# A change to a kernel

A Trainium2 kernel in Tile. Each change is traced through the code before it is run; then its result is given, and at the end why.

## The inputs

From the reference program:

~~~python
D_MODEL = 2048
BATCH = 1
SEQ = 512
DEPTH = 2
D_MIX = D_MODEL
CONV_W = D_MIX // 4
CONV_K = 3
SB_HEADS = 8
SB_HD = 128
SB_W = SB_HEADS * SB_HD
SB_BLOCK = 128
GLA_HEADS = 4
GLA_W = D_MIX - CONV_W - SB_W
GLA_DV = GLA_W // GLA_HEADS
GLA_DK = GLA_DV // 2
GLA_LR = 16
GLA_TAU = 16.0
GLA_CHUNK = 64
EPS = 1e-6
IN_SPLITS = (CONV_W,) * 4 + (SB_W,) * 4 + (GLA_HEADS * GLA_DK,) * 2 + (GLA_W,) * 2 + (GLA_LR,)
N_IN = sum(IN_SPLITS)
kernel_name = "hybrid_conv_stickbreak_gla_parallel"
_drawn_inputs = setup_inputs
def setup_inputs(seed: int = 0) -> dict:
    key = jax.random.key(seed)
    ks = jax.random.split(key, 12)
    f32 = jnp.float32
    n = lambda k, shape: jax.random.normal(k, shape, f32)
    x = n(ks[0], (BATCH, SEQ, D_MODEL))
    norm_g = 1.0 + 0.02 * n(ks[1], (DEPTH, D_MODEL))
    w_in = n(ks[2], (DEPTH, D_MODEL, N_IN)) * D_MODEL ** -0.5
    conv_w = n(ks[3], (DEPTH, CONV_K, CONV_W)) * CONV_K ** -0.5
    conv_b = 0.02 * n(ks[4], (DEPTH, CONV_W))
    sb_qn_g = 1.0 + 0.02 * n(ks[5], (DEPTH, SB_HD))
    sb_kn_g = 1.0 + 0.02 * n(ks[6], (DEPTH, SB_HD))
    gla_w_up = n(ks[7], (DEPTH, GLA_LR, GLA_HEADS * GLA_DK)) * GLA_LR ** -0.5
    gla_b_up = 0.02 * n(ks[8], (DEPTH, GLA_HEADS * GLA_DK))
    gla_on_g = 1.0 + 0.02 * n(ks[9], (DEPTH, GLA_DV))
    w_out = n(ks[10], (DEPTH, D_MIX, D_MODEL)) * (D_MIX ** -0.5) * 0.5
    return {"x": x, "norm_g": norm_g, "w_in": w_in, "conv_w": conv_w, "conv_b": conv_b,
            "sb_qn_g": sb_qn_g, "sb_kn_g": sb_kn_g, "gla_w_up": gla_w_up, "gla_b_up": gla_b_up,
            "gla_on_g": gla_on_g, "w_out": w_out}
def setup_inputs(seed=0):
    import zlib
    import numpy as np
    out = dict(_drawn_inputs(seed))
    spreads = {}
    factors = {'norm_g': 4.135,
     'conv_b': 26.472,
     'sb_qn_g': 35.278,
     'sb_kn_g': 35.661,
     'gla_b_up': 63.602,
     'gla_on_g': 64.0}
    for name, (base, spread) in spreads.items():
        noise = np.random.default_rng([zlib.crc32(name.encode()), seed]).standard_normal(out[name].shape)
        drawn = base * np.exp(spread * noise) if base else spread * noise
        out[name] = __import__('jax').numpy.asarray(drawn.astype(out[name].dtype))
    for name, factor in factors.items():
        out[name] = (out[name] * factor).astype(out[name].dtype)
    return out
~~~

## The kernel

This version passes the check below. Parts that the changes do not touch are left out, as marked.

~~~python
import concourse.bass as bass
import concourse.tile as tile
from concourse import bass_isa, mybir
from concourse._compat import with_exitstack
F32 = mybir.dt.float32
F16 = mybir.dt.float16
BF16 = mybir.dt.bfloat16
I32 = mybir.dt.int32
U8 = mybir.dt.uint8
AF = mybir.ActivationFunctionType
ALU = mybir.AluOpType
AX = mybir.AxisListType
LNEXP = "natural_log_exp_and_others"
PSUM = bass.MemoryType.PSUM
DRAM = bass.MemoryType.DRAM
P = 128
EPS = 1e-6
TAU = 16.0
XBITS = 8.0
RED = bass_isa.ReduceOp
CV_H, CV_B, CV_C, CV_G = 0, 512, 1024, 1536
SB_Q, SB_K, SB_V, SB_G = 2048, 3072, 4096, 5120
GL_Q, GL_K, GL_V, GL_G, GL_LR = 6144, 6400, 6656, 7168, 7680
QUICK = ((3, 4, 6), (3, 4, 5, 6))
CHUNKS = ((((3, 0), (2, 512)), (3, 2)), (((0, 0), (1, 128)), (0, 1)))
@with_exitstack
def hybrid_trunk(ctx, tc, x, norm_g, w_in, conv_w, conv_b, sb_qn_g, sb_kn_g,
                 gla_w_up, gla_b_up, gla_on_g, w_out, out):
    nc = tc.nc
    V, S, G, T = nc.vector, nc.scalar, nc.gpsimd, nc.tensor
    depth, D = norm_g.shape
    seq = x.shape[1]
    KT = D // P
    NT = seq // P
    HK = KT // 2
    GW = 256
    LR = 16
    GX = GW + LR
    NG = D // GW
    const = ctx.enter_context(tc.tile_pool(name="const", bufs=1))
    stage = ctx.enter_context(tc.tile_pool(name="stage", bufs=2))
    wpool = ctx.enter_context(tc.tile_pool(name="wpool", bufs=3))
    big = ctx.enter_context(tc.tile_pool(name="big", bufs=4))
    work = ctx.enter_context(tc.tile_pool(name="work", bufs=2))
    small = ctx.enter_context(tc.tile_pool(name="small", bufs=2))
    psp = ctx.enter_context(tc.tile_pool(name="psp", bufs=3, space=PSUM))
    psz = ctx.enter_context(tc.tile_pool(name="psz", bufs=2, space=PSUM))
    psm = ctx.enter_context(tc.tile_pool(name="psm", bufs=1, space=PSUM))
    dram = ctx.enter_context(tc.tile_pool(name="dram", bufs=1, space=DRAM))
    uid = [0]
    def nm(s):
        uid[0] += 1
        return f"{s}_{uid[0]}"
    def sm(n, tag, bufs=None):
        return small.tile([P, n], F32, tag=tag, name=nm(tag), bufs=bufs)
    def wk(shape, tag, bufs=None, dt=F32):
        return work.tile(shape, dt, tag=tag, name=nm(tag), bufs=bufs)
    def newbig(tag, shape, dt):
        return big.tile(shape, dt, tag="big", name=nm(tag))
    def bank(pool, tag):
        return pool.tile([P, 512], F32, tag=tag, name=nm("ps" + tag))
    def bank2():
        return psz.tile([P, 2, 512], F32, tag="z", name=nm("psz"))
    S.preload_act_table_set(LNEXP)
    xin = x.rearrange("b s d -> (b s) d")
    xs = dram.tile([seq, D], F32, tag="xs", name="xs")
    xt = [newbig("x", [P, 2, D], F32) for _ in range(2)]
    def xload(t):
        nc.sync.dma_start(xt[t // 2][:, t % 2, :], xin[t * P:(t + 1) * P, :])
    grow = wk([4, D // 4], "e")
    nc.sync.dma_start(grow, norm_g[0].rearrange("(r c) -> r c", r=4))
    ngr = const.tile([P, depth, KT], F32, tag="ngr", name="ngr")
    S.dma_start(ngr, norm_g.rearrange("l (p k) -> p l k", k=KT))
    xload(0)
    order = tc.manual_schedule(engines={mybir.EngineType.DVE, mybir.EngineType.Activation})
    order.__enter__()
    ones = const.tile([P, 1], F32, tag="ones", name="ones")
    V.memset(ones, 1.0)
    epst = const.tile([P, 1], F32, tag="epst", name="epst")
# ... lines 80 to 88 left out
    ident = const.tile([P, P], F32, tag="ident", name="ident")
    V.tensor_scalar(ident, colno, pno, None, ALU.is_equal)
    LEV = [64, 32, 16, 8, 4, 2, 1, 0]
    masks = const.tile([P, len(LEV), P], U8, tag="masks", name="masks")
    def make_masks():
        bits = wk([P, 2, P], "e", dt=I32)
        V.tensor_copy(bits[:, 0, :], colno)
        V.tensor_copy(bits[:, 1, :], pno.to_broadcast([P, P]))
        V.tensor_tensor(bits[:, 0, :], bits[:, 0, :], bits[:, 1, :], ALU.bitwise_xor)
        far = bits[:, 1, :].bitcast(F32)
        V.tensor_copy(far, bits[:, 0, :])
        V.tensor_scalar(bits[:, 1, :], bits[:, 1, :], 0x7F800000, None, ALU.bitwise_and)
        for li, h in enumerate(LEV):
            V.tensor_scalar(masks[:, li, :], far, float(h), None, ALU.is_equal)
    avg = const.tile([P, 1], F32, tag="avg", name="avg")
    G.memset(avg, 1.0 / P)
    HT = P // 2
    def gains(l):
        gb = [wk([P, D // 2], "g") for _ in range(2)]
        for h in range(2):
            S.dma_start(gb[h], norm_g[l, h * (D // 2):(h + 1) * (D // 2)].partition_broadcast(P))
        return gb
    NP = depth * (12 + 4 + 1 + 1 + 2 + 1)
# ... lines 112 to 126 left out
    par = const.tile([P, NP], F32, tag="par", name="par")
    def pcol(k, i):
        return par[:, base[k] + i:base[k] + i + 1]
    def allmax(src, n, tag):
        gm = sm(n, tag + "gm")
        G.partition_all_reduce(gm, src, P, RED.absmax)
        return gm
    def pow2(dst, m, lift, tag):
        c = sm(dst.shape[-1], tag + "pc")
        V.tensor_scalar(c, m, 2.0 ** -90, None, ALU.max)
        V.tensor_scalar(c.bitcast(I32), c.bitcast(I32), 0x7F800000, None, ALU.bitwise_and)
        V.tensor_scalar(dst, c, 2.0 ** lift, None, ALU.mult)
    def rsqrt(dst, src, scale, n, tag):
        r0 = sm(n, tag + "r0")
        S.activation(r0, src, AF.Ln, scale=scale, bias=epst)
        S.activation(r0, r0, AF.Exp, scale=-0.5)
        m = sm(n, tag + "rm")
        V.tensor_scalar(m, src, scale, EPS, ALU.mult, ALU.add)
        t = sm(n, tag + "rt")
        V.scalar_tensor_tensor(t, r0, -0.5, r0, ALU.mult, ALU.mult)
        V.tensor_tensor(t, t, m, ALU.mult)
        V.scalar_tensor_tensor(dst, t, 1.5, r0, ALU.add, ALU.mult)
    identb = const.tile([P, P], BF16, tag="identb", name="identb")
# ... lines 150 to 152 left out
    def gain_bits(i):
        S.activation(g3[:, i, :], grow, AF.Copy)
        if i < 2:
            V.tensor_tensor(grow, grow, g3[:, i, :], ALU.subtract)
    gps_ = [bank2(), bank2()]
    def spread(h):
        for a in range(2):
            r = 2 * h + a
            for i in range(3):
                T.matmul(gps_[h][:, a, :], identb[:4, r:r + 1].to_broadcast([4, P]), g3[:, i, :], start=i == 0,
                         stop=i == 2)
    def gain_copy(h):
        gb.append(wk([P, D // 2], "g"))
        S.activation(gb[h], gps_[h].rearrange("p a c -> p (a c)"), AF.Copy)
    xun = const.tile([P, depth], F32, tag="xun", name="xun")
    kg = const.tile([P, depth, P], F32, tag="kg", name="kg")
    zun = const.tile([P, depth], F32, tag="zun", name="zun")
    nzun = const.tile([P, depth], F32, tag="nzun", name="nzun")
    nbu = const.tile([P, depth, 2], F32, tag="nbu", name="nbu")
    onmax = const.tile([P, depth], F32, tag="onmax", name="onmax")
    gmx = sm(depth, "gmx")
    gain_bits(0)
    V.tensor_reduce(gmx, ngr, AX.X, ALU.max, apply_absolute_value=True)
# ... lines 176 to 186 left out
    xsc = const.tile([P, depth], F32, tag="xsc", name="xsc")
# ... lines 188 to 190 left out
    cmask = const.tile([P, P], BF16, tag="cmask", name="cmask")
    V.tensor_scalar(cmask, colno, pno, -1e30, ALU.is_ge, ALU.mult)
    after = const.tile([P, P], BF16, tag="after", name="after")
# ... lines 194 to 199 left out
            V.tensor_reduce(onmax[:, l:l + 1], pcol("on", l), AX.X, ALU.max, apply_absolute_value=True)
# ... lines 201 to 225 left out
        for gi in range(NG):
# ... lines 227 to 232 left out
    def load(i):
        with tc.high_priority():
            load_(i)
    staged, whole, peak, scales = {}, {}, {}, {}
    def junk(n):
        return wk([P, HK * GX], "junk", 1, dt=U8)[:, :n]
    def fetch(i):
        l, src, cols = specs[i]
        staged[i] = st = []
        whole[i] = stage.tile([P, KT, GX], F32, tag="st", name=nm("st"))
# ... lines 243 to 251 left out
    def wmax(i, h):
        n = sum(c[1] for c in specs[i][2])
        if h == 0:
            peak[i] = sm(2, "wm")
        S.activation(junk(HK * n).rearrange("p (k n) -> p k n", k=HK), staged[i][h][:, :, :n], AF.Square,
                     accum_out=peak[i][:, h:h + 1])
    def wscale(i):
# ... lines 259 to 276 left out
        u = sm(1, "wu", bufs=6)
        V.tensor_tensor(u, p2, mixun[l] if src is w_out else xun[:, l:l + 1], ALU.mult)
        loaded[i] = ([], u)
        scales[i] = sc
    def wpeak0(part):
        if part == 0:
            peak[0] = sm(3, "wm0")
        if part < 2:
            ks = slice(0, HK) if part == 0 else slice(HK // 2, HK)
            n = (ks.stop - ks.start) * GW
            S.activation(junk(n).rearrange("p (k n) -> p k n", n=GW), staged[0][part][:, ks, :GW], AF.Square,
                         accum_out=peak[0][:, part:part + 1])
        else:
            V.tensor_reduce(peak[0][:, 2:3], staged[0][1][:, :HK // 2, :GW], AX.XY, ALU.max,
                            apply_absolute_value=True)
    def whi0(h, q, eng):
        if q == 0:
            wh = wpool.tile([P, HK, GX], F16, tag="wh", name=nm("wh"))
            wl = wpool.tile([P, HK, GX], F16, tag="wl", name=nm("wl"))
            loaded[0][0].append((wh, wl))
        wh = loaded[0][0][h][0]
        ks = slice(q * (HK // 2), (q + 1) * (HK // 2))
        if eng is S:
            S.activation(wh[:, ks, :GW], staged[0][h][:, ks, :GW], AF.Copy, scale=scales[0])
        else:
            V.tensor_scalar(wh[:, ks, :GW], staged[0][h][:, ks, :GW], scales[0], None, ALU.mult)
    lasthi = {}
    def whi(i, h):
        n = sum(c[1] for c in specs[i][2])
        wh = wpool.tile([P, HK, GX], F16, tag="wh", name=nm("wh"))
        wl = wpool.tile([P, HK, GX], F16, tag="wl", name=nm("wl"))
        lasthi[i] = S.activation(wh[:, :, :n], staged[i][h][:, :, :n], AF.Copy, scale=scales[i])
        loaded[i][0].append((wh, wl))
    def wlo(i, h):
        n = sum(c[1] for c in specs[i][2])
        wh, wl = loaded[i][0][h]
        V.scalar_tensor_tensor(wl[:, :, :n], staged[i][h][:, :, :n], scales[i], wh[:, :, :n], ALU.mult, ALU.subtract)
    def load_(i):
        with tc.issue_after(lasthi[i - 1].ins):
            for h in range(2):
                wmax(i, h)
        wscale(i)
        if i in quick:
            wsums(i)
            return
        for h in range(2):
            whi(i, h)
            wlo(i, h)
    def wsums(i):
        sc = scales[i]
        b11, b12, b21, b22 = (whole[i][:, r::2, c * P:(c + 1) * P] for r in range(2) for c in range(2))
        room = []
        def split(b):
            if not room:
                if len(loaded[i][0]) < 6:
                    a = [wpool.tile([P, HK, GX], F16, tag=t, name=nm(t)).rearrange("p k c -> p (k c)")
                         for t in ("wh", "wl")]
                    room.extend([p_[:, n * HK * P:(n + 1) * HK * P] for p_ in a] for n in range(2))
                else:
                    room.append([wk([P, HK * P], t, dt=F16) for t in ("e", "ga")])
            h_, l_ = (a.rearrange("p (k c) -> p k c", c=P) for a in room.pop(0))
            hi = S.activation(h_, b, AF.Copy, scale=sc)
            V.scalar_tensor_tensor(l_, b, sc, h_, ALU.mult, ALU.subtract)
            loaded[i][0].append((h_, l_))
            return hi
        split(b11)
        split(b22)
        V.tensor_tensor(b22, b12, b22, ALU.add)
        V.tensor_tensor(b12, b11, b12, ALU.add)
        V.tensor_tensor(b11, b11, b22, ALU.add)
        split(b11)
        lasthi[i] = split(b22)
        split(b21)
        split(b12)
        V.tensor_tensor(b21, b11, b21, ALU.add)
        split(b21)
    def weights():
        i = cursor[0]
        cursor[0] += 1
        if i + 2 < len(specs):
            with tc.high_priority():
                fetch(i + 2)
        if i and i + 1 < len(specs):
            load(i + 1)
        return loaded.pop(i)
    fetch(0)
    for t in range(1, NT):
        xload(t)
    fetch(1)
    for dst, ap in rows:
        nc.sync.dma_start(dst, ap)
    ssq = sm(NT * NG, "ssq").rearrange("p (t g) -> p t g", g=NG)
    xscale = {}
    def xnorm(l, t):
        tot = ssq[:, t, 0:1]
        if l:
            tot = sm(1, "xtot")
            V.tensor_reduce(tot, ssq[:, t, :], AX.X, ALU.add)
        rstd = sm(1, "xrstd")
        rsqrt(rstd, tot, 1.0 / D, 1, "x")
        rs_ = sm(1, "xrs")
        V.tensor_tensor(rs_, rstd, xsc[:, l:l + 1], ALU.mult)
        xscale[t] = rs_
    def xgain(t, h):
        xv = xt[t // 2][:, t % 2, h * (D // 2):(h + 1) * (D // 2)]
        V.scalar_tensor_tensor(xv, xv, xscale[t], gb[h], ALU.mult, ALU.mult)
    xps = {}
    def xhigh(t, h, dst):
        xv = xt[t // 2][:, t % 2, :]
        xps[t, h] = ps = bank2().rearrange("p a (k c) -> p (a k) c", c=P)
        for i in range(HK):
            k = h * HK + i
            T.matmul(ps[:, i, :], xv[:, k * P:(k + 1) * P], ident, start=i % 4 == 0, stop=True, is_transpose=True,
                     skip_group_check=True)
        S.activation(dst[0][:, t, h * HK:(h + 1) * HK, :], ps, AF.Copy)
    def xlow(t, h, dst, on_pe):
        ps = xps.pop((t, h))
        xh, xl = (a[:, t, h * HK:(h + 1) * HK, :] for a in dst)
        if not on_pe:
            V.tensor_tensor(xl, ps, xh, ALU.subtract)
            return
        for i in range(0, HK, 4):
            T.matmul(ps[:, i:i + 4, :], negi, xh[:, i:i + 4, :], start=False, stop=True, skip_group_check=True)
        S.activation(xl, ps, AF.Copy)
    def xprep(l, t, dst):
        xnorm(l, t)
        for h in range(2):
            xgain(t, h)
            if t >= NT // 2:
                xhigh(t, h, dst)
                xlow(t, h, dst, False)
                continue
            xv = xt[t // 2][:, t % 2, h * (D // 2):(h + 1) * (D // 2)]
            parts = wk([P, 2, D // 2], *((("raw", 1), ("qp", 1))[h] if t else ("th", 2)), F16)
            S.activation(parts[:, 0], xv, AF.Copy)
            V.tensor_tensor(parts[:, 1], xv, parts[:, 0], ALU.subtract)
            for i in range(2):
                nc.sync.dma_start_transpose(dst[i][:, t, h * HK:(h + 1) * HK, :], parts[:, i])
    def halves(tag):
        return [newbig(tag, [P, NT, KT, P], F16) for _ in range(2)]
    mix = halves("x")
    def xsquare(t):
        S.activation(junk(D), xt[t // 2][:, t % 2, :], AF.Square, accum_out=ssq[:, t, 0:1])
# ... lines 420 to 445 left out
    xsquare(2)
    xlow(1, 0, mix, False)
    xlow(1, 1, mix, False)
    xnorm(0, 2)
    xgain(2, 0)
# ... lines 451 to 457 left out
    xgain(3, 1)
    xlow(2, 0, mix, False)
    xlow(2, 1, mix, False)
    wmax(1, 1)
    wscale(1)
    xhigh(3, 0, mix)
    xhigh(3, 1, mix)
    whi(1, 0)
    xlow(3, 0, mix, False)
    xlow(3, 1, mix, False)
    wlo(1, 0)
    whi(1, 1)
    wlo(1, 1)
    make_masks()
    order.__exit__(None, None, None)
    for l in range(depth):
        last = l == depth - 1
        xh, xl = mix
        def project_cols():
            w, u = weights()
            ps = [bank(psp, "p") for _ in range(2)]
            for h in range(2):
                wh, wl = w[h]
                for c, o in enumerate(ps):
                    cs = slice(c * P, (c + 1) * P)
                    for kk in range(HK):
                        k = h * HK + kk
                        st_ = (h == 0 and kk == 0)
                        en = (h == 1 and kk == HK - 1)
                        T.matmul(o, wh[:, kk, cs], xh[:, :, k, :], start=st_, stop=False)
                        T.matmul(o, wh[:, kk, cs], xl[:, :, k, :], start=False, stop=False)
                        T.matmul(o, wl[:, kk, cs], xh[:, :, k, :], start=False, stop=en)
            return ps, u
        def tok_mm(o, ah, al, w, t, k, n, st_, en):
            wh, wl = w[k // HK]
            kk = k % HK
            T.matmul(o, ah[:, t, k, :], wh[:, kk, :n], start=st_, stop=False, skip_group_check=True)
            T.matmul(o, ah[:, t, k, :], wl[:, kk, :n], start=False, stop=False, skip_group_check=True)
            T.matmul(o, al[:, t, k, :], wh[:, kk, :n], start=False, stop=en, skip_group_check=True)
        def project_toks(ah, al, late=()):
            w, u = weights()
            ps = [bank(psp, "p") for _ in range(2)]
            rounds = [[k for k in range(h * HK, (h + 1) * HK) if k not in late] for h in range(2)] + [list(late)]
            lastk = [q for q in rounds if q][-1][-1]
            for ks in rounds:
                for t in range(NT):
                    o = ps[t // 2][:, (t % 2) * GW:(t % 2 + 1) * GW]
                    for k in ks:
                        tok_mm(o, ah, al, w, t, k, GW, k == 0 and t % 2 == 0, k == lastk)
            return ps, u
        def msums():
            parts = [[wk([P, 2, HK, P], tag, bufs, F16) for _ in range(2)] for tag, bufs in
                     (("zw", None), ("v", None), ("th", 2))]
            parts.append([wk([P, 2, HK, P], tag, 1, F16) for tag in ("raw", "qp")])
            if last:
                room = [newbig("x", [P, 4, HK, P], F32)[:, n] for _ in range(2) for n in range(3)]
            for t in range(2):
                (h11, h12), (h21, h22), (l11, l12), (l21, l22) = (
                    (a[:, q, 0::2, :], a[:, q, 1::2, :]) for a in mix for q in (t, t + 2))
                def put(n, a):
                    hi, lo = (p_[:, t] for p_ in parts[n])
                    S.activation(hi, a, AF.Copy)
                    V.tensor_tensor(lo, a, hi, ALU.subtract)
                if last:
                    e, g, f = room[3 * t:3 * t + 3]
                else:
                    e, g, f = (wk([P, HK, P], tag) for tag in ("g", "g", "kT"))
                V.tensor_tensor(e, h21, h22, ALU.subtract)
                V.tensor_tensor(f, l21, l22, ALU.subtract)
                V.tensor_tensor(e, e, f, ALU.add)
                V.tensor_tensor(g, h11, e, ALU.subtract)
                V.tensor_tensor(g, g, l11, ALU.add)
                put(0, g)
                put(1, e)
                V.tensor_tensor(e, h12, g, ALU.subtract)
                V.tensor_tensor(e, e, l12, ALU.add)
                put(2, e)
                V.tensor_tensor(g, g, h22, ALU.subtract)
                V.tensor_tensor(g, g, l22, ALU.subtract)
                put(3, g)
            return parts
        def project_quick(sums):
            (w11, w22, wT2, wT3, w21, wt1, wT4), u = weights()
            (pa, pd), (pb, pf) = ([bk[:, n * GW:(n + 1) * GW] for n in range(2)]
                                  for bk in [bank(psp, "p") for _ in range(2)])
            a11, a12, a22 = ([a[:, 2 * r:2 * r + 2, c::2, :] for a in mix] for r, c in ((0, 0), (0, 1), (1, 1)))
            s_, a21_22, a12_s, a11_21 = sums
            def prod(o, w, a, start, stop=False):
                for t in range(2):
                    for kk in range(HK):
                        for i, (p_, q_) in enumerate(((0, 0), (0, 1), (1, 0))):
                            T.matmul(o[:, t * P:(t + 1) * P], a[p_][:, t, kk, :], w[q_][:, kk, :],
                                     start=start and t == kk == i == 0, stop=stop and kk == HK - 1 and i == 2,
                                     skip_group_check=True)
            def half(a, r, c):
                return y[:, 2 * r:2 * r + 2, c * P:(c + 1) * P], a.rearrange("p (t c) -> p t c", c=P)
            y = wk([P, NT, GW], "g")
            tmp = wk([P, 4, GW], "g")
            p1, v_, d7, u_ = (tmp[:, n, :] for n in range(4))
            prod(pa, w11, a11, True)
            S.activation(p1, pa, AF.Copy)
            prod(pf, w22, a12_s, True)
            prod(pb, wT2, s_, False)
            V.tensor_tensor(v_, pb, p1, ALU.subtract)
            prod(pd, wT3, a11_21, False)
            S.activation(d7, pd, AF.Copy)
            prod(pa, w21, a12, False)
            o, a = half(pa, 0, 0)
            S.activation(o, a, AF.Copy)
            prod(pb, wt1, a21_22, False, True)
            V.tensor_tensor(u_, pb, p1, ALU.subtract)
            o, a = half(pf, 0, 1)
            V.tensor_tensor(o, a, half(u_, 0, 1)[1], ALU.add)
            o, a = half(u_, 1, 1)
            V.tensor_tensor(o, a, half(d7, 1, 1)[1], ALU.subtract)
            yield 0, y[:, :2, :].rearrange("p a c -> p (a c)"), u
            prod(pd, wT4, a22, False, True)
            o, a = half(pd, 1, 0)
            V.tensor_tensor(o, a, half(v_, 1, 0)[1], ALU.subtract)
            yield 2, y[:, 2:, :].rearrange("p a c -> p (a c)"), u
        def project_by_token(ah, al, n):
            w, u = weights()
            ps = []
            for t in range(NT):
                o = bank(psp, "p")
                for i, (a_, part) in enumerate(((ah, 0), (al, 0), (ah, 1))):
                    for k in range(KT):
                        T.matmul(o[:, :n], a_[:, t, k, :], w[k // HK][part][:, k % HK, :n],
                                 start=i == 0 and k == 0, stop=i == 2 and k == KT - 1)
                ps.append(o)
                yield t, o, u
        def gate(ps, u, mx=None):
            g = wk([P, 2, seq], "g")
            for c in range(2):
                y = g[:, c, :]
                S.activation(y, ps[c], AF.Copy, scale=u)
                a = wk([P, seq], "ga")
                S.activation(a, y, AF.Abs)
                S.activation(a, a, AF.Exp, scale=-1.0)
                S.activation(a, a, AF.Ln, bias=1.0)
                V.scalar_tensor_tensor(a, y, 0.0, a, ALU.min, ALU.subtract)
                S.activation(a, a, AF.Exp)
                V.tensor_tensor(y, y, a, ALU.mult)
            if mx is not None:
                V.tensor_reduce(mx, g, AX.XY, ALU.max, apply_absolute_value=True)
            return g
        mix = halves("m")
        mh, ml = mix
        spare = [[mh[:, t, 4:12, :].rearrange("p k c -> p (k c)")[:, n * seq:(n + 1) * seq] for n in range(2)]
                 for t in range(NT)]
        src16, tgt16 = spare[:2], [[a.rearrange("p (t h c) -> p t h c", t=NT, h=2) for a in b] for b in spare[2:]]
        att16 = [ml[:, t, 4:12, :].rearrange("p k c -> p (k c)").rearrange("p (t h c) -> p t h c", t=NT, h=2)
                 for t in range(2)]
        for a in mh, ml:
            G.memset(a[:, :, 4:12, :], 0.0)
        pmix = sm(8, "pmix")
        split, common = set(), []
        def mixscale(j, m, tag, top=11.0):
            pow2(pmix[:, j:j + 1], m, -top, tag)
            s_ = sm(1, tag + "smix")
            V.reciprocal(s_, pmix[:, j:j + 1])
            return s_
        def mixsplit(k, y, s_, t0=0):
            y3 = y.rearrange("p (t c) -> p t c", c=P)
            ts_ = slice(t0, t0 + y3.shape[1])
            s_ = common[0] if common else s_
            split.add(k)
            S.activation(mh[:, ts_, k, :], y3, AF.Copy, scale=s_)
            V.scalar_tensor_tensor(ml[:, ts_, k, :], y3, s_, mh[:, ts_, k, :], ALU.mult, ALU.subtract)
        gv = [wk([P, 2, NT, GW], "v", dt=F16) for _ in range(2)]
        gu = sm(2, "gu")
        def split_v(v, t, o):
            S.activation(v[:, 0, t, :], o, AF.Copy, scale=2.0 ** -14)
            V.scalar_tensor_tensor(v[:, 1, t, :], o, 2.0 ** -14, v[:, 0, t, :], ALU.mult, ALU.subtract)
        for t, o, u in project_by_token(xh, xl, GW):
# ... lines 633 to 692 left out
        for p in range(2):
# ... lines 694 to 698 left out
            gsc.append(mixscale(6 + p, m, "g"))
        def split_src(e, dst, b):
            hi, lo = (dst(a) for a in src16[b])
            S.activation(hi, e, AF.Copy)
            V.tensor_tensor(lo, e, hi, ALU.subtract)
        def split_tgt(e, b):
            for hh in range(2):
                hs = slice(hh * HT, (hh + 1) * HT)
                eh = e[hs].rearrange("p (g c) -> p g c", c=HT)
                hi, lo = (a[hs, :, hh, :] for a in tgt16[b])
                S.activation(hi, eh, AF.Copy)
                V.tensor_tensor(lo, eh, hi, ALU.subtract)
        def mm3(o, sb, ss, tb, g0, g1):
            for i, (a, b) in enumerate(((0, 0), (0, 1), (1, 0))):
                T.matmul(o, src16[sb][a][:, ss], tgt16[tb][b][:, g0:g1].rearrange("p g h c -> p (g h c)"),
                         start=i == 0, stop=i == 2)
        tsl = [slice(t * P, (t + 1) * P) for t in range(NT)]
        for p in range(2):
# ... lines 717 to 722 left out
                def sides(a):
                    a4 = a.rearrange("p (b s j) -> p b s j", s=2, j=h)
                    return a4[:, :, 0, :], a4[:, :, 1, :]
# ... lines 726 to 759 left out
            for two, bias in ((0, (nT[:, p, 0:1], None, nT[:, p, 2:3], None)),
# ... lines 761 to 763 left out
                for t in range(NT):
                    tgt = int(t >= 2 if two else t % 2)
                    et = e[:, tgt, n[tgt] * P:(n[tgt] + 1) * P]
                    n[tgt] += 1
                    S.activation(et, Pp[:, tsl[t]], AF.Exp, scale=(-1.0 if tgt else 1.0) / TAU,
                                 bias=bias[t] if bias[t] is not None else 0.0)
                    V.scalar_tensor_tensor(et, et, 1.0, (q_ if tgt else k_)[:, tsl[t]], ALU.min, ALU.mult)
                split_src(e[:, 0, :], lambda a: a[:, :256], two)
                split_tgt(e[:, 1, :], two)
            for i in range(NT):
                S.activation(att16[0][:, i], attd[:, i], AF.Copy, scale=2.0 ** -21)
                V.scalar_tensor_tensor(att16[1][:, i], attd[:, i], 2.0 ** -21, att16[0][:, i], ALU.mult, ALU.subtract)
            ax = [wk([P, 2, 512], tag, dt=F16) for tag in ("za", "za", "e")]
# ... lines 777 to 782 left out
            for a, o in zip(ax, (aps[:, 0], aps[:, 1], aps2[:, 0])):
                S.activation(a[:, 0], o, AF.Copy, scale=2.0 ** -21)
                V.scalar_tensor_tensor(a[:, 1], o, 2.0 ** -21, a[:, 0], ALU.mult, ALU.subtract)
            ops2 = bank2()
            for hh in range(2):
                ops_ = ops2[:, hh, :]
                seqmm = [(tsl[t], t, [a[:, t, hh, :] for a in att16]) for t in range(NT)]
                for t, cs, a, g0, g1 in ((0, tsl[1], ax[0], 0, 2), (2, tsl[3], ax[0], 2, 4),
                                         (0, slice(256, 512), ax[1], 0, 4), (1, slice(256, 512), ax[2], 0, 4)):
                    seqmm.append((cs, t, [a[:, i].rearrange("p (g h c) -> p g h c", h=2, c=HT)[:, g0:g1, hh, :]
                                          for i in range(2)]))
                for i, (cs, t, a) in enumerate(seqmm):
                    for n, (vi, ai) in enumerate(((0, 0), (0, 1), (1, 0))):
                        T.matmul(ops_[:, cs], gv[p][:, vi, t, hh * P:(hh + 1) * P], a[ai], start=i == n == 0,
                                 stop=i == len(seqmm) - 1 and n == 2, skip_group_check=True)
            for hh in range(2):
                ops_ = ops2[:, hh, :]
# ... lines 800 to 803 left out
                ms = bank(psm, "m")
                T.matmul(ms, avg.to_broadcast([P, P]), sq, start=True, stop=True)
                r_ = wk([P, seq], "e")
                S.activation(r_, ms, AF.Ln, bias=epst)
                S.activation(r_, r_, AF.Exp, scale=-0.5)
                V.tensor_tensor(sq, r_, r_, ALU.mult)
                V.scalar_tensor_tensor(sq, ms, EPS, sq, ALU.add, ALU.mult)
                V.tensor_scalar(sq, sq, -0.5, 1.5, ALU.mult, ALU.add)
                V.tensor_tensor(r_, r_, sq, ALU.mult)
                V.tensor_tensor(o_, o_, r_, ALU.mult)
                V.scalar_tensor_tensor(o_, o_, pcol("on", l), gg[p][:, hh, :], ALU.mult, ALU.mult)
                mixsplit(12 + 2 * p + hh, o_, gsc[p])
        def weight_ratio():
            pmx = allmax(pmix, 8, "r")
            V.tensor_reduce(pmx[:, 0:1], pmx, AX.X, ALU.max)
            mixun[l] = pmx[:, 0:1]
            rp = sm(1, "rpm")
            V.reciprocal(rp, mixun[l])
            rt_ = sm(8, "ratio")
            V.tensor_scalar(rt_, pmix, rp, None, ALU.mult)
            for j in [j for j in range(8) if 2 * j in split]:
                ks = slice(2 * j, 2 * j + 1 + (2 * j + 1 in split))
                for m in mh, ml:
                    V.tensor_scalar(m[:, :, ks, :], m[:, :, ks, :], rt_[:, j:j + 1], None, ALU.mult)
            common.append(rp)
        def conv_in(j, then=lambda: None):
            ps, u = project_cols()
            hb = wk([P, 2, seq], "qT")
            for c in range(2):
                S.activation(hb[:, c, :], ps[c], AF.Copy, scale=u)
            then()
            ps, u = project_cols()
            uc = wk([P, 2, seq], "raw", 1) if j else wk([P, 2, seq], "zw")
            for c in range(2):
                V.scalar_tensor_tensor(uc[:, c, :], ps[c], u, hb[:, c, :], ALU.mult, ALU.mult)
            y = wk([P, 2, seq], "kT")
            for c in range(2):
                ch = 2 * j + c
                def w_(i):
                    return pcol("cw", (l * 3 + i) * 4 + ch)
                V.tensor_scalar(y[:, c, :], uc[:, c, :], w_(2), pcol("cb", l * 4 + ch), ALU.mult, ALU.add)
                for d in (1, 2):
                    V.scalar_tensor_tensor(y[:, c, d:], uc[:, c, :seq - d], w_(2 - d), y[:, c, d:], ALU.mult, ALU.add)
            then()
            return y
        def conv_out(j, y, then=lambda: None):
# ... lines 850 to 853 left out
            def limit(m):
                V.tensor_reduce(m, y, AX.XY, ALU.max, apply_absolute_value=True)
                return m
            then()
            if j:
                V.tensor_scalar(bound[:, 1:2], limit(bound[:, 0:1]), loaded[cursor[0]][1], 2.0 ** 29, ALU.mult, ALU.mult)
                s_ = mixscale(j, bound[:, 1:2], "c", 12.0)
                weight_ratio()
            ps, u = project_cols()
            for c in range(2):
                V.scalar_tensor_tensor(y[:, c, :], ps[c], u, y[:, c, :], ALU.mult, ALU.mult)
            if not j:
                s_ = mixscale(j, limit(bound[:, 0:1]), "c")
            for c in range(2):
                mixsplit(2 * j + c, y[:, c, :], s_)
        conv_out(0, conv_in(0))
        later = []
        def go():
            if later:
                later.pop(0)()
        def attend(j, qT, kT, vh, vl, vu, g, s_):
            th = [None, None]
            def scores(hh):
                th[hh] = wk([P, 2, 10, P], "th", 2, F16)
                for n, (qtiles, _) in enumerate(CHUNKS):
                    zw = sum((t + 1) * P for t, _ in qtiles)
                    z = bank2().rearrange("p a c -> p (a c)")
                    for t, o in qtiles:
                        for i, (a_, b_) in enumerate(((0, 0), (0, 1), (1, 0))):
                            T.matmul(z[:, o:o + (t + 1) * P], qT[:, a_, t, hh, :], kT[:, b_, :t + 1, hh, :],
                                     start=i == 0 and o % 512 == 0, stop=i == 2, skip_group_check=True)
                    a = wk([P, 896], "za")
                    parts = a.bitcast(F16)
                    a = a[:, :zw]
                    zs = zun[:, l:l + 1]
                    S.activation(a, z[:, :zw], AF.Abs, scale=zs)
                    S.activation(a, a, AF.Exp, scale=-1.0)
                    S.activation(a, a, AF.Ln, bias=1.0)
                    w = wk([P, zw], "zw")
                    S.activation(w, z[:, :zw], AF.Relu, scale=nzun[:, l:l + 1])
                    V.scalar_tensor_tensor(w, w, -1.0, a, ALU.mult, ALU.subtract)
                    V.scalar_tensor_tensor(a, z[:, :zw], zs, w, ALU.mult, ALU.subtract)
# ... lines 896 to 910 left out
            def values(hh):
# ... lines 912 to 927 left out
                for n, (_, cols) in enumerate(CHUNKS):
                    q0 = min(cols)
                    a = op[:, 2 * n:2 * n + 2, :]
                    V.scalar_tensor_tensor(y[:, q0:q0 + 2, :], a[:, ::-1, :] if cols[0] > cols[1] else a, vu[:, 1:2],
                                           g[:, hh, q0 * P:(q0 + 2) * P].rearrange("p (t c) -> p t c", c=P),
                                           ALU.mult, ALU.mult)
                mixsplit(4 + 2 * j + hh, y.rearrange("p t c -> p (t c)"), s_)
            later.extend((lambda: scores(0), lambda: scores(1), lambda: values(0), lambda: values(1)))
        for j in range(4):
            bm = sm(2, "bm")
            ps, u = project_toks(xh, xl)
            vhl = wk([P, 2, NT, GW], "v", dt=F16)
            vh, vl = vhl[:, 0], vhl[:, 1]
            for b in range(2):
                bs = slice(2 * b, 2 * b + 2)
                v3 = ps[b].rearrange("p (a c) -> p a c", a=2)
                S.activation(vh[:, bs, :], v3, AF.Copy, scale=2.0 ** -14)
                V.scalar_tensor_tensor(vl[:, bs, :], v3, 2.0 ** -14, vh[:, bs, :], ALU.mult, ALU.subtract)
            V.tensor_reduce(bm[:, 0:1], vh, AX.XY, ALU.max, apply_absolute_value=True)
            vu = sm(2, "vu")
            V.tensor_scalar(vu[:, 0:1], u, 2.0 ** 14, None, ALU.mult)
# ... lines 949 to 954 left out
            V.scalar_tensor_tensor(m, gm, vu[:, 0:1], bm[:, 1:2], ALU.mult, ALU.mult)
            s_ = mixscale(2 + j, m, "b")
            go()
            qkT = []
            for gain in (None, kg[:, l, :]):
                ps, u = project_toks(xh, xl)
                sq = sm(8, "qs")
                raw = wk([P, NT, GW], "raw", 1)
                for b in range(2):
                    rb = raw[:, 2 * b:2 * b + 2, :]
                    S.activation(rb, ps[b].rearrange("p (a c) -> p a c", a=2), AF.Copy)
                    e = wk([P, 2 * GW], "e")
                    S.activation(e, rb.rearrange("p a c -> p (a c)"), AF.Square)
# ... lines 968 to 973 left out
                if gain is None:
                    r8 = raw.rearrange("p a (h c) -> p (a h) c", c=P)
                    V.tensor_tensor(r8, r8, rs.rearrange("p (a o) -> p a o", o=1).to_broadcast([P, 8, P]), ALU.mult)
                else:
                    for t in range(NT):
                        for hh in range(2):
                            rp = raw[:, t, hh * P:(hh + 1) * P]
                            V.scalar_tensor_tensor(rp, rp, rs[:, 2 * t + hh:2 * t + hh + 1], gain, ALU.mult, ALU.mult)
                top = 2.0 ** 10 if gain is None else 1.0
                parts = wk([P, 2, NT * GW], "qp", 1, F16)
                S.activation(parts[:, 0], raw.rearrange("p t c -> p (t c)"), AF.Copy, scale=top)
                V.scalar_tensor_tensor(parts[:, 1], raw.rearrange("p t c -> p (t c)"), top, parts[:, 0],
                                       ALU.mult, ALU.subtract)
                nT_ = wk([P, 2, NT, 2, P], "kT" if qkT else "qT", dt=F16)
                for i in range(2):
                    nc.sync.dma_start_transpose(nT_[:, i].rearrange("p t h c -> p (t h) c"), parts[:, i])
                qkT.append(nT_)
                go()
            attend(j, *qkT, vh, vl, vu, g, s_)
        conv_out(1, conv_in(1, go), go)
        while later:
            go()
        if not last:
            xt = [newbig("x", [P, 2, D], F32) for _ in range(2)]
            ssq = sm(NT * NG, "ssq").rearrange("p (t g) -> p t g", g=NG)
        res_src = xin if l == 0 else xs
        def finish(gi, t, n, ps, u, rt, ot):
            cs = slice(gi * GW, (gi + 1) * GW)
            dst = ot[:, t:t + n, :] if last else xt[t // 2][:, t % 2:t % 2 + n, cs]
            V.scalar_tensor_tensor(dst, ps.rearrange("p (a c) -> p a c", c=GW)[:, :n, :], u, rt[:, t:t + n, :],
                                   ALU.mult, ALU.add)
            to = out[0] if last else xs
            nc.sync.dma_start(to[t * P:(t + n) * P, cs].rearrange("(t p) c -> p t c", p=P), dst)
            if not last:
                for i in range(n):
                    S.activation(junk(GW), dst[:, i, :], AF.Square, accum_out=ssq[:, t + i, gi:gi + 1])
        for gi in range(NG):
            rt = wk([P, NT, GW], "qT")
            S.dma_start(rt, res_src[:, gi * GW:(gi + 1) * GW].rearrange("(t p) c -> p t c", p=P))
            ot = wk([P, NT, GW], "kT") if last else None
            if gi == 1:
                sums = msums()
            if gi in QUICK[l]:
                for t, o, u in project_quick(sums):
                    finish(gi, t, 2, o, u, rt, ot)
                if gi == max(QUICK[l]) and not last:
                    gb = gains(l + 1)
            elif gi == NG - 1:
                for t, o, u in project_by_token(mh, ml, GW):
                    finish(gi, t, 1, o[:, :GW], u, rt, ot)
                    if not last:
                        with tc.high_priority():
                            xprep(l + 1, t, mix)
            else:
                ps, u = project_toks(mh, ml, (11, 2, 3) if gi < 2 else ())
                for b in range(2):
                    finish(gi, 2 * b, 2, ps[b], u, rt, ot)
_INS = ["x", "norm_g", "w_in", "conv_w", "conv_b", "sb_qn_g", "sb_kn_g",
        "gla_w_up", "gla_b_up", "gla_on_g", "w_out"]
_OUTS = [((1, 512, 2048), "float32")]
def kernel(**inputs):
    import numpy as _np
    import concourse.bacc as _bacc
    import concourse.tile as _tile
    from concourse import mybir as _mybir
    from concourse.bass_utils import run_bass_kernel_spmd as _run
    nc = _bacc.Bacc("TRN2", target_bir_lowering=False, num_devices=1)
    arrays, args = {}, []
    for name in _INS:
        a = _np.ascontiguousarray(inputs[name])
        arrays[f"in_{name}_dram"] = a
        args.append(nc.dram_tensor(f"in_{name}_dram", a.shape, _mybir.dt.from_np(a.dtype), kind="ExternalInput").ap())
    for i, (shape, dtype) in enumerate(_OUTS):
        dt = _mybir.dt.from_np(_np.dtype(dtype))
        args.append(nc.dram_tensor(f"out_{i}_dram", shape, dt, kind="ExternalOutput").ap())
    with _tile.TileContext(nc, schedule_with_timeline_sim=True) as tc:
        hybrid_trunk(tc, *args)
    r = _run(nc, [arrays], core_ids=[0])
    got = tuple(r.results[0][f"out_{i}_dram"] for i in range(len(_OUTS)))
    return got[0]
~~~

## The check

Each version is built for the chip and then run in the instruction-level simulator with its race detector on. The run must end, and the outputs must be finite and agree with the reference within bounds. A version can fail by a data race, a semaphore race, a deadlock, NaN or inf, wrong values, a read of memory that it has not written, or a refusal by the build. The simulator fills memory that was never written with NaN and refuses most reads of bytes that still belong to an earlier tile. Tile gives a tile its slot at its first write; tiles of one tag take their slots in the order in which the code first writes them, while other ready work may be reordered; a deadlock over slots is found when the kernel is built. The race detector takes semaphore waits and drains, with what follows from them, as order. Queue order serves between TensorE's matmuls and transposes, except in the row-tile case below; on another engine it does not order a compute instruction's write after an earlier compute instruction's read, whatever the distance. It also counts as data races, when nothing orders them, two engines on one PSUM bank and 32-partition quadrant, reads included; two matmuls from different row tiles of one tiling mode into one bank and quadrant; and two Pool instructions in which different Q7 cores both read or both write the same 16 partitions, the cores being counted from each operand's start partition. A wait on an engine's compute instruction covers its earlier compute instructions. Most reads of SBUF or PSUM bytes last written under another tensor's name are refused, padding included.

## Change 1, to the kernel above

~~~diff
--- before.py
+++ after.py
@@ -22,6 +22,7 @@
 SB_Q, SB_K, SB_V, SB_G = 2048, 3072, 4096, 5120
 GL_Q, GL_K, GL_V, GL_G, GL_LR = 6144, 6400, 6656, 7168, 7680
 QUICK = ((3, 4, 6), (3, 4, 5, 6))
+AHEAD = (8, 99, 99)
 CHUNKS = ((((3, 0), (2, 512)), (3, 2)), (((0, 0), (1, 128)), (0, 1)))
 @with_exitstack
 def hybrid_trunk(ctx, tc, x, norm_g, w_in, conv_w, conv_b, sb_qn_g, sb_kn_g,
@@ -340,16 +341,16 @@
             loaded[i][0].append((h_, l_))
             return hi
         split(b11)
+        V.tensor_tensor(b11, b11, b12, ALU.add)
+        V.tensor_tensor(b12, b12, b22, ALU.add)
+        split(b12)
+        V.tensor_tensor(b12, b11, b22, ALU.add)
+        split(b12)
+        lasthi[i] = split(b22)
+        V.tensor_tensor(b22, b12, b21, ALU.add)
+        split(b21)
+        split(b11)
         split(b22)
-        V.tensor_tensor(b22, b12, b22, ALU.add)
-        V.tensor_tensor(b12, b11, b12, ALU.add)
-        V.tensor_tensor(b11, b11, b22, ALU.add)
-        split(b11)
-        lasthi[i] = split(b22)
-        split(b21)
-        split(b12)
-        V.tensor_tensor(b21, b11, b21, ALU.add)
-        split(b21)
     def weights():
         i = cursor[0]
         cursor[0] += 1
@@ -509,6 +510,8 @@
             parts = [[wk([P, 2, HK, P], tag, bufs, F16) for _ in range(2)] for tag, bufs in
                      (("zw", None), ("v", None), ("th", 2))]
             parts.append([wk([P, 2, HK, P], tag, 1, F16) for tag in ("raw", "qp")])
+            def do(f, *a):
+                steps.append(f(*a))
             if last:
                 room = [newbig("x", [P, 4, HK, P], F32)[:, n] for _ in range(2) for n in range(3)]
             for t in range(2):
@@ -517,27 +520,26 @@
                 def put(n, a):
                     hi, lo = (p_[:, t] for p_ in parts[n])
                     S.activation(hi, a, AF.Copy)
-                    V.tensor_tensor(lo, a, hi, ALU.subtract)
+                    do(V.tensor_tensor, lo, a, hi, ALU.subtract)
                 if last:
                     e, g, f = room[3 * t:3 * t + 3]
                 else:
                     e, g, f = (wk([P, HK, P], tag) for tag in ("g", "g", "kT"))
-                V.tensor_tensor(e, h21, h22, ALU.subtract)
-                V.tensor_tensor(f, l21, l22, ALU.subtract)
-                V.tensor_tensor(e, e, f, ALU.add)
-                V.tensor_tensor(g, h11, e, ALU.subtract)
-                V.tensor_tensor(g, g, l11, ALU.add)
+                do(V.tensor_tensor, f, h22, l22, ALU.add)
+                do(V.tensor_tensor, e, h21, f, ALU.subtract)
+                do(V.tensor_tensor, e, e, l21, ALU.add)
+                do(V.tensor_tensor, g, h11, e, ALU.subtract)
+                do(V.tensor_tensor, g, g, l11, ALU.add)
                 put(0, g)
+                do(V.tensor_tensor, f, g, f, ALU.subtract)
+                put(3, f)
                 put(1, e)
-                V.tensor_tensor(e, h12, g, ALU.subtract)
-                V.tensor_tensor(e, e, l12, ALU.add)
+                do(V.tensor_tensor, e, h12, g, ALU.subtract)
+                do(V.tensor_tensor, e, e, l12, ALU.add)
                 put(2, e)
-                V.tensor_tensor(g, g, h22, ALU.subtract)
-                V.tensor_tensor(g, g, l22, ALU.subtract)
-                put(3, g)
             return parts
         def project_quick(sums):
-            (w11, w22, wT2, wT3, w21, wt1, wT4), u = weights()
+            (w11, wT3, wT2, w22, w21, wt1, wT4), u = weights()
             (pa, pd), (pb, pf) = ([bk[:, n * GW:(n + 1) * GW] for n in range(2)]
                                   for bk in [bank(psp, "p") for _ in range(2)])
             a11, a12, a22 = ([a[:, 2 * r:2 * r + 2, c::2, :] for a in mix] for r, c in ((0, 0), (0, 1), (1, 1)))
@@ -556,11 +558,11 @@
             p1, v_, d7, u_ = (tmp[:, n, :] for n in range(4))
             prod(pa, w11, a11, True)
             S.activation(p1, pa, AF.Copy)
-            prod(pf, w22, a12_s, True)
-            prod(pb, wT2, s_, False)
-            V.tensor_tensor(v_, pb, p1, ALU.subtract)
             prod(pd, wT3, a11_21, False)
             S.activation(d7, pd, AF.Copy)
+            prod(pb, wT2, s_, True)
+            V.tensor_tensor(v_, pb, p1, ALU.subtract)
+            prod(pf, w22, a12_s, False)
             prod(pa, w21, a12, False)
             o, a = half(pa, 0, 0)
             S.activation(o, a, AF.Copy)
@@ -823,8 +825,8 @@
             V.tensor_scalar(rt_, pmix, rp, None, ALU.mult)
             for j in [j for j in range(8) if 2 * j in split]:
                 ks = slice(2 * j, 2 * j + 1 + (2 * j + 1 in split))
-                for m in mh, ml:
-                    V.tensor_scalar(m[:, :, ks, :], m[:, :, ks, :], rt_[:, j:j + 1], None, ALU.mult)
+                S.activation(mh[:, :, ks, :], mh[:, :, ks, :], AF.Copy, scale=rt_[:, j:j + 1])
+                V.tensor_scalar(ml[:, :, ks, :], ml[:, :, ks, :], rt_[:, j:j + 1], None, ALU.mult)
             common.append(rp)
         def conv_in(j, then=lambda: None):
             ps, u = project_cols()
@@ -997,11 +999,16 @@
             xt = [newbig("x", [P, 2, D], F32) for _ in range(2)]
             ssq = sm(NT * NG, "ssq").rearrange("p (t g) -> p t g", g=NG)
         res_src = xin if l == 0 else xs
+        steps, out_ = [], {}
+        def order(a, b):
+            tc.add_manual_dep(a.ins, b.ins.name, mybir.DependencyInfo(
+                mybir.DependencyClass.NoSync, mybir.DependencyReason.DATA), reason="order")
         def finish(gi, t, n, ps, u, rt, ot):
             cs = slice(gi * GW, (gi + 1) * GW)
             dst = ot[:, t:t + n, :] if last else xt[t // 2][:, t % 2:t % 2 + n, cs]
-            V.scalar_tensor_tensor(dst, ps.rearrange("p (a c) -> p a c", c=GW)[:, :n, :], u, rt[:, t:t + n, :],
-                                   ALU.mult, ALU.add)
+            out_.setdefault(gi, []).append(
+                V.scalar_tensor_tensor(dst, ps.rearrange("p (a c) -> p a c", c=GW)[:, :n, :], u, rt[:, t:t + n, :],
+                                       ALU.mult, ALU.add))
             to = out[0] if last else xs
             nc.sync.dma_start(to[t * P:(t + n) * P, cs].rearrange("(t p) c -> p t c", p=P), dst)
             if not last:
@@ -1013,6 +1020,12 @@
             ot = wk([P, NT, GW], "kT") if last else None
             if gi == 1:
                 sums = msums()
+                for a in steps[AHEAD[0]:]:
+                    order(a, out_[0][1])
+            if gi == 2:
+                for n in range(2):
+                    for a in steps[AHEAD[1 + n]:]:
+                        order(a, out_[1][n])
             if gi in QUICK[l]:
                 for t, o, u in project_quick(sums):
                     finish(gi, t, 2, o, u, rt, ot)
@@ -1025,7 +1038,7 @@
                         with tc.high_priority():
                             xprep(l + 1, t, mix)
             else:
-                ps, u = project_toks(mh, ml, (11, 2, 3) if gi < 2 else ())
+                ps, u = project_toks(mh, ml, (11, 2, 3) if not gi else ())
                 for b in range(2):
                     finish(gi, 2 * b, 2, ps[b], u, rt, ot)
 _INS = ["x", "norm_g", "w_in", "conv_w", "conv_b", "sb_qn_g", "sb_kn_g",
~~~

### Trace

1. The hunks, in order.
- `AHEAD = (8, 99, 99)`: new constant.
- `wsums`: new order of the in-place fp32 sums on `whole[i]` and of seven `split` calls (tags wh, wl, e, ga).
- `msums`: `do` records VectorE instructions in `steps`; sums over e, g, f (tags g, g, kT, or big) reordered.
- `project_quick`: new weight unpack order; `start` flags moved on two PSUM banks of tag p.
- `weight_ratio`: the mh rescale moves from VectorE to ScalarE, in place, fp16.
- `steps`, `out_`, `order`: manual NoSync edges between msums instructions and `finish`.
- `project_toks`: the late list (11, 2, 3) now applies to gi = 0 only.

2. wsums algebra. Old list: B11, B22, B11+B12+B22, B12+B22, B21, B11+B12, and wT4 = B11+B12+B22+B21. New sequence: split B11; b11 = B11+B12; b12 = B12+B22, split (wT3); b12 = b11+b22 = B11+B12+B22, split (wT2); split B22; b22 = b12+b21, the sum of all four; split B21; split b11 (wt1); split b22 (wT4). This matches `(w11, wT3, wT2, w22, w21, wt1, wT4)`. Each overwrite follows the split of the old value, and Tile tracks those hazards. Room order is unchanged: six splits in three wh/wl pairs, the seventh in e/ga.

3. msums algebra. f = A22; e = h21 - f + l21 = A21-A22; g = A11-e; part 0 = g; part 3 = g-f = A11-A21; part 1 = e; part 2 = A12-g. These are the old four values with slightly different fp32 rounding. Every e, g, f is written before it is read. First writes: f (kT), then e, g. Tags raw/qp are now first written before v and th, which are different tags. In layer 0 f(t=0) lives to `put(3, f)`; kT has two slots, and `ot` is None there, so f of both trips fits. For tag g, trip 1's e and g wait on trip 0's e and g, whose readers are all inside msums.

4. PSUM flags. Bank 0 holds pa, pd; bank 1 holds pb, pf. `prod` writes `o[:, t*P:(t+1)*P]`, so a "GW-wide" quarter gets columns 0..255 or 256..511. The Trainium skill, PSUM — Partial Sum Buffer, states that a first matmul clears the written-bits over the whole bank, and later ones overwrite where clear and add where set. Bank 0: pa starts, pd overwrites then accumulates, pa later adds w21, pd adds wT4. Bank 1: `prod(pb, wT2, s_, True)` is now first, pf follows without start into disjoint columns, pb adds wt1. One start per bank, issued first. `v_` reads pb before wt1, `d7` reads pd before wT4, as the algebra needs. Readers and matmuls share a tile, so Tile orders same-bank pairs.

5. ScalarE rescale. `S.activation(mh..., mh..., AF.Copy, scale=rt_[:, j:j + 1])` has SBUF operands, fp16 in and out, an fp32 [P, 1] scale; the pattern is partition, t, k, c with k and c contiguous. Ratios are powers of two, so the product equals the VectorE one. `rt_` is written just above. The `ks` ranges are those already split. The Trainium skill, ScalarE: Activation LUTs, puts copy in every table set.

6. Late list. With gi = 1 and `late=()`: rounds are 0..7, 8..15, empty; `lastk` = 15; start stays at `k == 0 and t % 2 == 0`. All k are split before the output loop. Only order changes.

7. Name `order`. The earlier `order = tc.manual_schedule(...)` is exited before the layer loop, so rebinding is harmless. `steps` is bound before `msums()` is called at gi = 1. Each trip records 5+1+1+1+1+2+1 = 12 instructions, 24 in all. `steps[8:]` holds 16; `steps[99:]` is empty, so the gi = 2 edges vanish. `out_[0]` has two entries from `for b in range(2)`, so index 1 exists.

8. Direction of the edge. `add_manual_dep(a.ins, b.ins.name, ...)` takes an instruction object and a name. Here a is a later-traced msums instruction, b the earlier `finish(0, 2, ...)`. The name AHEAD = 8 fits the reading "eight steps may run ahead, the rest follow finish". The parameters are called from and to, which permits either direction. Both are traced below.

9. Reading one: steps 8..23 wait for finish(0)[1]. This agrees with program order. finish(0)[1] needs ps[1], rt (tag qT), and its destination xt[1] or ot. Can a destination wait on msums? Layer 0: tag big has four slots holding xh, xl, mh, ml; the two xt tiles take those of xh, xl, whose last readers are the conv projections. Last layer: ot(0) takes a kT slot freed by conv y and the last kT. Neither waits on msums, so no cycle forms.

10. Reading two: finish(0)[1] waits for steps 8..23. The parts lie in zw, v, th, raw, qp, freed by attention and conv. Layer 0: e, g, f slots come from gates, gains and kT tiles, all earlier; xt[1] is a big tile and msums takes none. Last layer: `room` takes two big slots released by xh, xl; big is not used by finish there. ot(0) is first written by finish(0)[0], which is unconstrained. Does msums wait on PSUM or weights? It reads only mix. `load(i + 1)` VectorE work needs wpool slots released by matmuls; psp has three slots, so gi = 1's second bank waits on finish(0)[0] only. No cycle appears here either. The edge is same-engine NoSync and adds no data access.

11. Weight slots. wh/wl have three slots, and a quick group takes all three pairs. Its first pair now holds w11 and wT3, read first and second; the second wT2 and w22, read third and fourth. Release order still follows allocation. wT4 in e/ga is read last, unchanged. Space is unchanged. Lines of fetch, wscale, conv_out and attend are left out; the verdict does not rest on them.

12. Weighing. The algebra, PSUM flags and first writes all close. The riskiest new item is the manual edge in `order(a, out_[0][1])`, which steps 9 and 10 find acyclic either way. Next is pf without start, closed by `prod(pb, wT2, s_, True)` issued before it. The version should pass; a build refusal over the edge is the residual risk.

Verdict before the run: it passes the check (chance of passing: 80 in 100).

### Result

The version deadlocked.

~~~text
DeadlockException: Deadlock detected!
Tile x_1919_17453 (needed by I-17461, InstTensorTensor from kernel.py::514) is waiting for a slot of tag 'big' of pool 'big' (bufs=4); all of that tag's slots are held by m_1099_10112, m_1100_10113, x_1918_17452, x_1920_17454.
Tile wh_1971_17983 (needed by I-17985, InstActivation from kernel.py::339) is waiting for a slot of tag 'wh' of pool 'wpool' (bufs=3); all of that tag's slots are held by wh_1950_17737, wh_1952_17746, wh_1954_17753.
Tile qT_2006_18761 (needed by I-18762, InstDMACopy from kernel.py::1019) is waiting for a slot of tag 'qT' of pool 'work' (bufs=2); all of that tag's slots are held by qT_1960_17961, qT_1983_18361.
Tile st_1985_18364 (needed by I-18365, InstDMACopy from kernel.py::248) is waiting for a slot of tag 'st' of pool 'stage' (bufs=2); all of that tag's slots are held by st_1941_17718, st_1962_17964.
If the tiles on a line above must be live at the same time, raise bufs= for their tag or give some of them another tag.
  line 1062, in kernel: with _tile.TileContext(nc, schedule_with_timeline_sim=True) as tc:
~~~

## Trying a fix

The first line of the message is the fault. In the last layer `mh` and `ml` (m_1099, m_1100) hold two of the four `big` slots. The comprehension for `room` evaluates `newbig` six times, so e, g, f of trip 0 are three separate full-slot tiles: x_1918, x_1919, x_1920. The old order finished f at `e + f` before g was first written, so two slots served. Change 1 writes f, then e, and keeps f until `put(3, f)`; I-17461, `g = h11 - e`, therefore needs a third slot, while f waits for g. The wh, qT and st lines follow: quick groups cannot consume weights without the sums. A repair must keep e, g and f live together within two slots. Each tile already has four quarters, so one tile per trip, sliced three ways, keeps the new algebra.

~~~diff
--- before.py
+++ after.py
@@ -514,5 +514,5 @@
                 steps.append(f(*a))
             if last:
-                room = [newbig("x", [P, 4, HK, P], F32)[:, n] for _ in range(2) for n in range(3)]
+                room = [b[:, n] for b in [newbig("x", [P, 4, HK, P], F32) for _ in range(2)] for n in range(3)]
             for t in range(2):
                 (h11, h12), (h21, h22), (l11, l12), (l21, l22) = (
~~~

Two tiles of 16 KiB per partition replace six, and they fit the two slots that `xh` and `xl` release; `finish` takes no big tile in this layer. Within a trip e, g and f are disjoint 4 KiB quarters, each written before it is read. The slot size does not grow. The remaining risk is a fault in the manual edges or the quick products of the last layer that this deadlock hid, but layer 0 already builds with the same pattern. Chance of passing: 90 in 100.

The patched version passed the check.

The run confirms that two `big` tiles serve both trips and that no second deadlock, race or wrong value was hidden; the patched version was not run on a chip. The patch cures the fault for the check, keeps every line of the change's new order and adds no edges. "A repair must keep e, g and f live together within two slots" is too strict: f in another tag with room would serve too. No other printed line needs mending.

## Why change 1 failed

The check states the rule: a tile gets its slot at its first write, and a deadlock over slots is found when the kernel is built. A comprehension evaluates its element expression once per element, so a tile call that stands there makes a tile each time.

Before the change the same `room` line was harmless. f was last read by `V.tensor_tensor(e, e, f, ALU.add)`, before g's first write, so g could take f's slot.

On a chip. The build stops while the instructions are being ordered, so no program exists and nothing reaches a chip.

The trace in hindsight. Step 10 went wrong: "Last layer: `room` takes two big slots released by xh, xl". It counts two slots, but the comprehension makes six tiles: the element expression runs 2 × 3 = 6 times, and trip 0 alone needs three of them live at once.

Step 3 saw f's longer life, "f(t=0) lives to `put(3, f)`", but tested it only for layer 0's tags g and kT, never for the `if last` branch. Counting the `big` tiles live at g's first write gives mh, ml, f, e, g: five against four slots, all from printed lines.

"No cycle appears here either" in step 10 and the pass forecast in step 12 are therefore false. So is step 12's "first writes all close". In step 1, a `start` flag moves on one bank only, from pf to pb; pa and pd keep theirs. In step 2, "Each overwrite follows the split of the old value" fails for b12, whose first value is never split; its overwrite is right because b11 has already taken that value in. In step 4, pa, pd, pb and pf are halves of a bank, not quarters. The counts 12, 24 and 16 hold. The `order` edge ranked riskiest is not the fault: `order(a, out_[0][1])` remains in the patched version, which passed.

To carry over. When a change moves a temporary's last read past another temporary's first write, count the tiles of that tag live at that write against `bufs`, in every branch that allocates them. Expand comprehensions by hand to see how many tiles are really created.
